# A change to a kernel

A Trainium2 kernel in Tile for eight cores. Each change is traced through the code before it is run; then its result is given, and at the end why.

## The inputs

From the reference program:

~~~python
D_MODEL = 1024
BATCH = 1
SEQ = 512
DEPTH = 2
CHUNK = 64
N_MIXERS = 4
Q_BLOCK = 128
EPS = 1e-6
SUBLN_EPS = 1e-5
NEG = -1e30
N_BUCKETS = 32
MAX_DISTANCE = 128
N_ATT_HEADS = 8
DA_HEADS = N_ATT_HEADS
DA_DIM = D_MODEL // (2 * DA_HEADS)
DA_VDIM = 2 * DA_DIM
CONV_WIDTH = 31
SA_HEADS = N_ATT_HEADS
SA_DIM = D_MODEL // SA_HEADS
SA_LATENT = 256
IDX_HEADS = 8
IDX_DIM = 64
TOPK_MAX = 256
SA_QBLOCK = 64
SA_IN = D_MODEL + SA_LATENT + IDX_HEADS * IDX_DIM + IDX_DIM + IDX_HEADS
SG_CHUNK = 128
SG_WIDTH = 2 * D_MODEL
SG_GROUPS = 8
FFN_DIM = 2816
FFN_CONV = 3
kernel_name = "hybrid_streaming_interleaved_trunk"
~~~

The reference program's inputs, by name, type and shape, before any split over the cores:

~~~text
x: bfloat16 [1, 512, 1024]
c: bfloat16 [1, 1024]
rel_table: bfloat16 [32, 8]
ada_w: bfloat16 [2, 1024, 6144]
ada_b: bfloat16 [2, 6144]
norm_g: bfloat16 [2, 2, 1024]
final_g: bfloat16 [1024]
da_w_in: bfloat16 [1, 1024, 3072]
da_lam: bfloat16 [1, 4, 64]
da_subln_g: bfloat16 [1, 128]
da_w_out: bfloat16 [1, 1024, 1024]
cv_w_pw1: bfloat16 [1, 1024, 2048]
cv_b_pw1: bfloat16 [1, 2048]
cv_w_dw: bfloat16 [1, 31, 1024]
cv_b_dw: bfloat16 [1, 1024]
cv_ln_g: bfloat16 [1, 1024]
cv_ln_b: bfloat16 [1, 1024]
cv_w_pw2: bfloat16 [1, 1024, 1024]
cv_b_pw2: bfloat16 [1, 1024]
sa_w_in: bfloat16 [0, 1024, 1864]
sa_kv_g: bfloat16 [0, 256]
sa_w_uk: bfloat16 [0, 256, 8, 128]
sa_w_uv: bfloat16 [0, 256, 8, 128]
sa_w_out: bfloat16 [0, 1024, 1024]
sg_w_in: bfloat16 [0, 1024, 4096]
sg_b_in: bfloat16 [0, 4096]
sg_ln_g: bfloat16 [0, 2048]
sg_ln_b: bfloat16 [0, 2048]
sg_w_s: bfloat16 [0, 8, 128, 128]
sg_b_s: bfloat16 [0, 8, 128]
sg_w_out: bfloat16 [0, 2048, 1024]
sg_b_out: bfloat16 [0, 1024]
ff_w_up: bfloat16 [2, 1024, 5632]
ff_w_dw: bfloat16 [2, 3, 5632]
ff_b_dw: bfloat16 [2, 5632]
ff_w_down: bfloat16 [2, 2816, 1024]
~~~

## The kernel

This version passes the check below.

~~~python
import numpy as np
import concourse.bass as bass
from concourse import mybir
BF = mybir.dt.bfloat16
F32 = mybir.dt.float32
I32 = mybir.dt.int32
F16 = mybir.dt.float16
ACTF = mybir.ActivationFunctionType
OP = mybir.AluOpType
AX = mybir.AxisListType
GROUPS = [list(range(8))]
NEG = -1e30
LAM0 = 0.2
MW = (128, 128, 96)
def input_shard_spec():
    e = ("core_a", "core_b", "hbm")
    return {
        "rel_table": (None, e),
        "ff_w_down": (None, e, None),
        "cv_w_dw": (None, None, e),
        "cv_b_dw": (None, e),
    }
def _onehot():
    rel = np.arange(-511, 129)
    n = np.abs(rel)
    large = np.full_like(n, 8)
    for i, t in enumerate((12, 16, 23, 32, 46, 64, 91)):
        large = np.where(n >= t, 9 + i, large)
    b = np.where(n < 8, n, large) + np.where(rel > 0, 16, 0)
    oh = np.zeros((32, 640), np.float32)
    oh[b, np.arange(640)] = 1.0
    return oh
RS = 0.38420359
def kernel(tc, ins, outs):
    import ml_dtypes
    nc = tc.nc
    out = outs[0]
    pid = nc.sync.partition_id()
    oh_dram = nc.inline_tensor(_onehot().astype(ml_dtypes.bfloat16), name="bucket_onehot")
    fv_dram = nc.dram_tensor("fv_scratch", [1, 640], BF)
    eng = {mybir.EngineType.PE, mybir.EngineType.Activation, mybir.EngineType.DVE, mybir.EngineType.SP, mybir.EngineType.Pool}
    with tc.sbuf_pool(name="wp", bufs=1) as wp, tc.sbuf_pool(name="work", bufs=2) as sp, \
            tc.psum_pool(name="ps", bufs=5) as pp, tc.psum_pool(name="po", bufs=1) as pop, \
            tc.psum_pool(name="pb", bufs=2) as pbp, tc.manual_schedule(engines=eng):
        def load(dst, src):
            nc.sync.dma_start(out=dst, in_=src)
        def psum():
            return pp.tile([128, 512], F32, name="ps")
        def psumb(dt=BF):
            return pbp.tile([128, 1024], dt, name="pb")
        def bc(ap, n):
            return ap.unsqueeze(2).to_broadcast([ap.shape[0], ap.shape[1], n])
        def bck(ap):
            return ap.unsqueeze(1).to_broadcast([128, 8, ap.shape[1]])
        V_AB, V_NG, NV1 = 0, 12, 44
        abrow = wp.tile([12, 128], BF, name="abrow")
        ngrow = wp.tile([32, 128], BF, name="ngrow")
        crow = wp.tile([8, 128], BF, name="crow")
        load(crow[:], ins["c"][0].rearrange("(k p) -> k p", p=128))
        xt = wp.tile([128, 4, 1024], BF, name="xt")
        def load_x(i):
            load(xt[:, i], ins["x"][0, 128 * i:128 * i + 128])
        load_x(0)
        load_x(1)
        ada = [wp.tile([128, 8, 3, 256], BF, name=f"ada{l}") for l in range(2)]
        def load_ada(l, jj, k0):
            load(ada[l][:, k0:k0 + 4, jj, :],
                 ins["ada_w"][l, 128 * k0:128 * k0 + 512, bass.ds(pid * 256 + 2048 * jj, 256)]
                 .rearrange("(k p) c -> p k c", p=128))
        for k0 in (0, 4):
            load_ada(0, 0, k0)
        for a in range(2):
            load(abrow[6 * a:6 * a + 6],
                 ins["ada_b"][:, :].rearrange("l (j q) -> (l j) q", j=3)[:, bass.ds(pid * 256 + 128 * a, 128)])
        tabc = wp.tile([32, 1], BF, name="tabc")
        oh = wp.tile([32, 640], BF, name="oh")
        win = wp.tile([128, 3, 8, 128], BF, name="win")
        def load_win(j, k0):
            load(win[:, j, k0:k0 + 4, :],
                 ins["da_w_in"][0, 128 * k0:128 * k0 + 512, bass.ds(pid * 128 + 1024 * j, 128)]
                 .rearrange("(k p) c -> p k c", p=128))
        load_win(0, 0)
        load_win(0, 4)
        load_win(1, 0)
        V_FG, V_LG, V_LB, V_PB2, V_BD, V_B1, NV2 = 0, 8, 16, 24, 32, 33, 35
        vrow2 = wp.tile([NV2, 128], BF, name="vrow2")
        sgrow = wp.tile([1, 128], BF, name="sgrow")
        lamr = wp.tile([128, 4, 64], BF, name="lamr")
        xo_row = wp.tile([64, 1024], BF, name="xo_row")
        drow = wp.tile([8, 2, 352], BF, name="drow")
        cwr = wp.tile([31, 128], BF, name="cwr")
        bm = wp.tile([128, 512], BF, name="bm")
        wout = wp.tile([128, 8, 1024], BF, name="wout")
        def load_bm():
            load(bm[:], bass.AP(fv_dram, 0, [[1, 128], [1, 512]]))
        def load_rest0():
            small = [(vrow2[V_BD:V_BD + 1], ins["cv_b_dw"][:, :]), (cwr[:], ins["cv_w_dw"][0])]
            for off, nm in ((V_FG, "final_g"), (V_LG, "cv_ln_g"), (V_LB, "cv_ln_b"), (V_PB2, "cv_b_pw2")):
                src = ins[nm][:] if nm == "final_g" else ins[nm][0]
                small.append((vrow2[off:off + 8], src.rearrange("(k p) -> k p", p=128)))
            for i in range(2):
                small.append((vrow2[V_B1 + i:V_B1 + i + 1], ins["cv_b_pw1"][:, bass.ds(pid * 128 + 1024 * i, 128)]))
            for l in range(2):
                for g in range(2):
                    small.append((drow[3 * l:3 * l + 3, g], ins["ff_w_dw"][l, :, bass.ds(pid * 352 + 2816 * g, 352)]))
                    small.append((drow[6 + l:7 + l, g], ins["ff_b_dw"][l:l + 1, bass.ds(pid * 352 + 2816 * g, 352)]))
            small = small[-8:] + small[:-8]
            def one():
                if small:
                    load(*small.pop(0))
            for jj in (1, 2):
                for k0 in (0, 4):
                    load_ada(0, jj, k0)
                    one()
            for r in range(8):
                load(wout[:, r], ins["da_w_out"][0, 128 * r:128 * r + 128])
                one()
                if r in (1, 3):
                    h = r // 2
                    load(xo_row[32 * h:32 * h + 32], ins["x"][0, bass.ds(pid * 32 + 256 * h, 32), :])
            while small:
                one()
            return small
        wup, wdn = [], []
        def ff_loads(l):
            up = wp.tile([128, 8, 2, 352], BF, name=f"wup{l}", tag=("wup0", "wout")[l])
            dn = wp.tile([128, 3, 1024], BF, name=f"wdn{l}", tag=("wdn0", "win")[l])
            wup.append(up)
            wdn.append(dn)
            res = []
            for k in range(0, 8, 2):
                for g in range(2):
                    res.append((up[0:1, k, g, 0:2], up[:, k:k + 2, g],
                                ins["ff_w_up"][l, 128 * k:128 * k + 256, bass.ds(pid * 352 + 2816 * g, 352)]
                                .rearrange("(k p) c -> p k c", p=128)))
            for m in range(3):
                res.append((dn[0:1, m, 0:2], dn[:MW[m], m], ins["ff_w_down"][l, 128 * m:128 * m + MW[m]]))
            return res
        def pw2_loads():
            return [(pw2[0:1, r, 0:2], pw2[:, r], ins["cv_w_pw2"][0, 128 * r:128 * r + 128]) for r in range(8)]
        def batch(loads, n):
            nc.vector.memset(loads[0][0], 0.0)
            for _ in range(n):
                _, d, s_ = loads.pop(0)
                load(d, s_)
        pw1 = wp.tile([128, 8, 2, 128], BF, name="pw1")
        pw2 = wp.tile([128, 8, 1024], BF, name="pw2")
        def load_rest1():
            nc.vector.memset(ada[1][0:1, 0, 0, 0:2], 0.0)
            for jj in range(3):
                for k0 in (0, 4):
                    load_ada(1, jj, k0)
        def load_pw1():
            nc.vector.memset(pw1[0:1, 0, 0, 0:2], 0.0)
            for g in range(2):
                load(pw1[:, :, g], ins["cv_w_pw1"][0, :, bass.ds(pid * 128 + 1024 * g, 128)].rearrange("(k p) c -> p k c", p=128))
        warm = wp.tile([128, 256], BF, name="warm")
        nc.vector.memset(warm[:], 0.0)
        ident = wp.tile([128, 128], BF, name="ident")
        nc.gpsimd.memset(ident[:], 0.0)
        nc.gpsimd.affine_select(out=ident[:], in_=ident[:], compare_op=OP.not_equal, fill=1.0, base=0,
                                pattern=[[-1, 128]], channel_multiplier=1)
        identf = wp.tile([128, 128], F32, name="identf")
        nc.vector.tensor_copy(identf[:], ident[:])
        identh = wp.tile([128, 128], F16, name="identh")
        nc.vector.tensor_copy(identh[:], ident[:])
        nc.gpsimd.dma_start(out=tabc[:], in_=ins["rel_table"][:, :])
        nc.gpsimd.dma_start(out=oh[:], in_=oh_dram[:, :])
        nc.gpsimd.dma_start(out=ngrow[:], in_=ins["norm_g"][:, :, :].rearrange("l n (k p) -> (l n k) p", p=128))
        nc.gpsimd.dma_start(out=lamr[:], in_=ins["da_lam"][0].partition_broadcast(128))
        nc.gpsimd.dma_start(out=sgrow[:], in_=ins["da_subln_g"][:, :])
        anti = wp.tile([128, 128], BF, name="anti")
        nc.gpsimd.memset(anti[:], 0.0)
        nc.gpsimd.affine_select(out=anti[:], in_=anti[:], compare_op=OP.not_equal, fill=1.0, base=-127,
                                pattern=[[1, 128]], channel_multiplier=1)
        ones = wp.tile([128, 128], BF, name="ones")
        nc.vector.memset(ones[:], 1.0 / 1024.0)
        e_hi = float(np.float32(1024e-6).astype(ml_dtypes.bfloat16))
        e_lo = float(np.float32(1024e-6 - e_hi).astype(ml_dtypes.bfloat16))
        epsr = wp.tile([128, 32], BF, name="epsr")
        nc.vector.memset(epsr[:], 0.0)
        nc.vector.memset(epsr[0:1, :], e_hi)
        nc.vector.memset(epsr[32:33, :], e_lo)
        mhalf = wp.tile([128, 2], F32, name="mhalf")
        nc.vector.memset(mhalf[:], -0.5)
        def rpow(ms):
            r = sp.tile([128, 2], F32, name="rpow")
            nc.gpsimd.tensor_tensor(out=r[:], in0=ms, in1=mhalf[:], op=OP.pow)
            return r
        def warm_pe(n):
            if n == 0:
                return
            ps = psum()
            for _ in range(n):
                nc.tensor.matmul(ps[:, 0:256], warm[:, 0:128], warm[:], start=True, stop=True)
        warm_pe(7)
        pv = psumb()
        nc.tensor.transpose(pv[:, 0:8], crow[:], ident[:8, :8])
        cT = wp.tile([128, 8], F32, name="cT")
        nc.vector.tensor_copy(cT[:], pv[:, 0:8])
        cth = wp.tile([128, 8], F32, name="cth")
        nc.scalar.activation(cth[:], cT[:], ACTF.Tanh, scale=0.5)
        nc.vector.scalar_tensor_tensor(out=cth[:], in0=cth[:], scalar=1.0, in1=cT[:], op0=OP.add, op1=OP.mult)
        cact = wp.tile([128, 8], F16, name="cact")
        nc.vector.tensor_scalar(out=cact[:], in0=cth[:], scalar1=0.5, scalar2=None, op0=OP.mult)
        warm_pe(10)
        vT = wp.tile([128, NV1], F32, name="vT")
        def ab_cols():
            pv = psumb()
            nc.tensor.transpose(pv[:, 0:12], abrow[:], ident[:12, :12])
            nc.vector.tensor_copy(vT[:, 0:12], pv[:, 0:12])
        def ng_cols():
            pv = psumb()
            nc.tensor.transpose(pv[:, 0:32], ngrow[:], ident[:32, :32])
            nc.vector.tensor_scalar(out=vT[:, V_NG:NV1], in0=pv[:, 0:32], scalar1=RS, scalar2=None, op0=OP.mult)
        mods = {}
        def allgather(mine, every, pat, stream):
            with tc.collective(replica_groups=GROUPS, shared_outs=[every], sems=1, stream=stream) as cc:
                (r,) = cc.sems
                inc = cc.remote_dma_broadcast_einops(every, mine, remote_sem=r, repeat=pat)
                cc.wait_inc(r, inc, acquire=[every])
        cur = []
        def send_in(cc, sems, mine, every, **pat):
            incs = [cc.remote_dma_broadcast_einops(e, m, remote_sem=r, **pat) for r, m, e in zip(sems, mine, every)]
            for r, i, e in zip(sems, incs, every):
                cc.wait_inc(r, i, acquire=[e])
        class shared:
            def __init__(self, outs, n, stream):
                self.cm = tc.collective(replica_groups=GROUPS, shared_outs=outs, sems=n, stream=stream)
            def __enter__(self):
                cc = self.cm.__enter__()
                cur.append((cc, list(cc.sems)))
            def __exit__(self, *a):
                cur.pop()
                return self.cm.__exit__(*a)
        def allgather2(mine, every, pat, stream):
            n = len(mine)
            if cur:
                cc, sems = cur[-1]
                send_in(cc, [sems.pop(0) for _ in range(n)], mine, every, repeat=pat)
                return
            with tc.collective(replica_groups=GROUPS, shared_outs=every, sems=n, stream=stream) as cc:
                send_in(cc, cc.sems, mine, every, repeat=pat)
        def alltoall(mine, every, pat, stream):
            if cur:
                cc, sems = cur[-1]
                send_in(cc, [sems.pop(0)], [mine], [every], rearrange=pat)
                return
            with tc.collective(replica_groups=GROUPS, shared_outs=[every], sems=1, stream=stream) as cc:
                (r,) = cc.sems
                inc = cc.remote_dma_broadcast_einops(every, mine, remote_sem=r, rearrange=pat)
                cc.wait_inc(r, inc, acquire=[every])
        def ada_part(l, jjs, tag):
            n = len(jjs)
            ps = psum()
            for i, jj in enumerate(jjs):
                for a in range(2):
                    c0 = 2 * i + a
                    for k in range(8):
                        nc.tensor.matmul(ps[:, c0:c0 + 1], ada[l][:, k, jj, 128 * a:128 * a + 128], cact[:, k:k + 1],
                                         start=(k == 0), stop=(k == 7))
            return lambda: ada_send(l, jjs, tag, ps)
        def ada_send(l, jjs, tag, ps):
            n = len(jjs)
            mine = wp.tile([128, n, 2], F32, name=f"am{tag}")
            bias = vT[:, V_AB:V_AB + 12].rearrange("p (a x) -> p x a", a=2)[:, 3 * l + jjs[0]:3 * l + jjs[0] + n]
            nc.vector.tensor_tensor(out=mine[:], in0=ps[:, 0:2 * n].rearrange("p (j c) -> p j c", c=2), in1=bias, op=OP.add)
            ev = wp.tile([128, n, 16], F32, name=f"ae{tag}")
            allgather(mine[:], ev[:].rearrange("p j (r c) -> p j r c", c=2), "R p j c -> S p j R c", "ada")
            for i, jj in enumerate(jjs):
                mods[(l, 2 * jj)] = ev[:, i, 0:8]
                mods[(l, 2 * jj + 1)] = ev[:, i, 8:16]
        def gain(l, which):
            sc = mods[(l, 1 if which == 0 else 4)]
            a = wp.tile([128, 8], F32, name=f"gain{l}{which}")
            o = V_NG + (l * 2 + which) * 8
            nc.vector.scalar_tensor_tensor(out=a[:], in0=sc, scalar=1.0, in1=vT[:, o:o + 8], op0=OP.add, op1=OP.mult)
            return a[:]
        def rsq_steps(ms, n):
            y0 = sp.tile([128, n], F32, name=f"rs_y{n}")
            t = sp.tile([128, n], F32, name=f"rs_t{n}")
            v = sp.tile([128, n], F32, name=f"rs_v{n}")
            stt = nc.vector.scalar_tensor_tensor
            tt = nc.vector.tensor_tensor
            return v, [
                lambda: nc.vector.tensor_scalar(out=y0[:].bitcast(I32), in0=ms.bitcast(I32), scalar1=-0.5, scalar2=1597403007.0,
                                                op0=OP.mult, op1=OP.add),
                lambda: tt(out=t[:], in0=y0[:], in1=y0[:], op=OP.mult),
                lambda: tt(out=t[:], in0=t[:], in1=ms, op=OP.mult),
                lambda: stt(out=v[:], in0=t[:], scalar=-3.30390914, in1=t[:], op0=OP.add, op1=OP.mult),
                lambda: stt(out=v[:], in0=v[:], scalar=4.90667284, in1=y0[:], op0=OP.add, op1=OP.mult),
            ]
        def run(steps, fill=None):
            for st in steps:
                st()
                if fill:
                    fill.pop(0)()
            while fill:
                fill.pop(0)()
        def rsq(ms, n, fill=None):
            v, steps = rsq_steps(ms, n)
            run(steps[:1])
            run(steps[1:], fill)
            return v
        xo = [wp.tile([128, 8, 32], F32, name=f"xo{h}") for h in range(2)]
        def new_ht(nm):
            t = [wp.tile([128, 8, 258], F16, name=f"ht{nm}{h}", tag=f"ht{h}", bufs=2) for h in range(2)]
            nc.gpsimd.memset(t[0][:, :, 0:2], 0.0)
            return t
        xsq = {}
        def x_sq_a(h):
            ssq = wp.tile([128, 2], F32, name=f"xssq{h}")
            xsq[h] = ssq
            scr = sp.tile([128, 1024], BF, name="xscr", bufs=2)
            nc.scalar.activation(scr[:], xt[:, 2 * h], ACTF.Square, accum_out=ssq[:, 0:1])
            scr2 = sp.tile([128, 1024], BF, name="xscr", bufs=2)
            nc.vector.scalar_tensor_tensor(out=scr2[:], in0=xt[:, 2 * h + 1], scalar=1.0, in1=xt[:, 2 * h + 1],
                                           op0=OP.mult, op1=OP.mult, accum_out=ssq[:, 1:2])
        def x_sq_p():
            ssq = wp.tile([128, 2], F32, name="xssq1")
            xsq[1] = ssq
            scr = sp.tile([128, 1024], BF, name="xscr", bufs=2)
            nc.scalar.activation(scr[:], xt[:, 2], ACTF.Square, accum_out=ssq[:, 0:1])
        def x_sq_d():
            scr2 = sp.tile([128, 1024], BF, name="xscr", bufs=2)
            nc.vector.scalar_tensor_tensor(out=scr2[:], in0=xt[:, 3], scalar=1.0, in1=xt[:, 3],
                                           op0=OP.mult, op1=OP.mult, accum_out=xsq[1][:, 1:2])
        def x_sq_b(h, fill=()):
            ms = wp.tile([128, 2], F32, name=f"xms{h}")
            nc.vector.tensor_scalar(out=ms[:], in0=xsq[h][:], scalar1=1.0 / 1024, scalar2=1e-6, op0=OP.mult, op1=OP.add)
            r = rpow(ms[:])
            for f in fill:
                f()
            dgr = wp.tile([128, 2, 128], F16, name=f"dgr{h}")
            for i in range(2):
                nc.vector.tensor_scalar(out=dgr[:, i], in0=identh[:], scalar1=r[:, i:i + 1], scalar2=1.0 / RS,
                                        op0=OP.mult, op1=OP.mult)
            return dgr
        def x_tr(h, dgr):
            pss = []
            for kk in range(4):
                ps = psum()
                for k in range(2):
                    for i in range(2):
                        nc.tensor.matmul(ps[:, 256 * k + 128 * i:256 * k + 128 * i + 128],
                                         xt[:, 2 * h + i, 128 * (2 * kk + k):128 * (2 * kk + k) + 128], dgr[:, i],
                                         start=True, stop=True)
                pss.append(ps)
            return pss
        def x_ev(h, pss, ht, a1, s1, Ks=(0, 1, 2, 3, 4, 5, 6, 7)):
            for K in Ks:
                src = pss[K // 2][:, 256 * (K % 2):256 * (K % 2) + 256]
                dst = ht[h][:, K, 2:258]
                if K // 2 % 2 == 0:
                    nc.vector.tensor_scalar(out=dst, in0=src, scalar1=a1[:, K:K + 1], scalar2=s1[:, K:K + 1], op0=OP.mult, op1=OP.add)
                else:
                    nc.scalar.activation(dst, src, ACTF.Identity, bias=s1[:, K:K + 1], scale=a1[:, K:K + 1])
        qT = wp.tile([128, 512], F16, name="qT")
        kT = wp.tile([128, 512], F16, name="kT")
        vv = wp.tile([128, 4, 128], BF, name="vv")
        def qkv(h, ht, parts="qkv"):
            ht, o = ht[h], 2
            if "q" in parts:
                pq = psum()
                for k in range(8):
                    nc.tensor.matmul(pq[:, 0:256], win[:, 0, k], ht[:, k, o:o + 256], start=(k == 0), stop=(k == 7))
                nc.vector.tensor_scalar(out=qT[:, 256 * h:256 * h + 256], in0=pq[:, 0:256], scalar1=0.125, scalar2=None, op0=OP.mult)
            if "k" in parts:
                pk = psum()
                for k in range(8):
                    nc.tensor.matmul(pk[:, 0:256], win[:, 1, k], ht[:, k, o:o + 256], start=(k == 0), stop=(k == 7))
                nc.scalar.copy(kT[:, 256 * h:256 * h + 256], pk[:, 0:256])
            if "v" in parts:
                pvv = psum()
                for i in range(2):
                    for k in range(8):
                        nc.tensor.matmul(pvv[:, 128 * i:128 * i + 128], ht[:, k, o + 128 * i:o + 128 * i + 128], win[:, 2, k],
                                         start=(k == 0), stop=(k == 7))
                nc.scalar.copy(vv[:, 2 * h:2 * h + 2].rearrange("p a b -> p (a b)"), pvv[:, 0:256])
        oT = [wp.tile([128, 256], BF, name=f"oT{h}") for h in range(2)]
        oR = [wp.tile([128, 8, 32], BF, name=f"oR{h}") for h in range(2)]
        att = {}
        opsum = {}
        def lg(i):
            w = 128 * (i + 1)
            ps = [psum()[:, 0:w], psum()[:, 0:w]]
            for m in range(2):
                nc.tensor.matmul(ps[m], anti[:], bm[:, 384 - 128 * i:512], start=True, stop=False)
                nc.tensor.matmul(ps[m], qT[64 * m:64 * m + 64, 128 * i:128 * i + 128], kT[64 * m:64 * m + 64, 0:w],
                                 start=False, stop=True)
            sm = sp.tile([128, 2], F32, name="sm")
            nm = sp.tile([128, 2], F32, name="nm")
            es = []
            for m in range(2):
                nc.vector.tensor_reduce(out=nm[:, m:m + 1], in_=ps[m], axis=AX.X, op=OP.max, negate=True)
                e = sp.tile([128, 512], F16, name=f"e{m}")
                nc.scalar.activation(e[:, 0:w], ps[m], ACTF.Exp, bias=nm[:, m:m + 1], accum_out=sm[:, m:m + 1])
                es.append(e)
            att[i] = (es, sm)
        def sm2_parts(i):
            w = 128 * (i + 1)
            es, sm = att[i]
            st = {}
            def a():
                rs = sp.tile([128, 2], F32, name="rs")
                st["rs"] = rs
                nc.vector.reciprocal(rs[:], sm[:])
            def b():
                rs = st["rs"]
                nc.vector.tensor_tensor(out=rs[:, 1:2], in0=rs[:, 1:2], in1=nlam[:], op=OP.mult)
                p1 = sp.tile([128, 512], F16, name="p1")
                st["p1"] = p1
                nc.vector.tensor_scalar(out=p1[:, 0:w], in0=es[0][:, 0:w], scalar1=rs[:, 0:1], scalar2=None, op0=OP.mult)
            def c():
                p = sp.tile([128, 512], F16, name="p")
                nc.vector.scalar_tensor_tensor(out=p[:, 0:w], in0=es[1][:, 0:w], scalar=st["rs"][:, 1:2], in1=st["p1"][:, 0:w],
                                               op0=OP.mult, op1=OP.add)
                att[i] = p
            return [a, b, c]
        def sm2(i):
            for f in sm2_parts(i):
                f()
        def tp(i, wn=0):
            h, ii = i // 2, i % 2
            w = 128 * (i + 1)
            p = att[i]
            if ii == 0:
                opsum[h] = (pop.tile([128, 512], F32, name="po"), sp.tile([128, 2], F32, name="ossq"))
            ops, ossq = opsum[h]
            pb = psumb(F16)
            for kb in range(i + 1):
                nc.tensor.transpose(pb[:, 128 * kb:128 * kb + 128], p[:, 128 * kb:128 * kb + 128], identh[:])
            pT = sp.tile([128, 512], F16, name="pT")
            nc.scalar.copy(pT[:, 0:w], pb[:, 0:w])
            warm_pe(wn)
            for kb in range(i + 1):
                nc.tensor.matmul(ops[:, 128 * ii:128 * ii + 128], pT[:, 128 * kb:128 * kb + 128], vv[:, kb],
                                 start=(kb == 0), stop=(kb == i))
            scr = sp.tile([128, 128], BF, name="oscr")
            nc.scalar.activation(scr[:], ops[:, 128 * ii:128 * ii + 128], ACTF.Square, accum_out=ossq[:, ii:ii + 1])
        def subln(h, fill=None):
            ops, ossq = opsum[h]
            ms = sp.tile([128, 2], F32, name="oms")
            nc.vector.tensor_scalar(out=ms[:], in0=ossq[:], scalar1=1.0 / 128, scalar2=1e-5, op0=OP.mult, op1=OP.add)
            r = rpow(ms[:])
            for f in fill or ():
                f()
            on = sp.tile([128, 2, 128], F16, name="on")
            for ii in range(2):
                nc.vector.tensor_scalar(out=on[:, ii], in0=ops[:, 128 * ii:128 * ii + 128], scalar1=r[:, ii:ii + 1],
                                        scalar2=1.0 / RS, op0=OP.mult, op1=OP.mult)
            att["on"] = on
        def o_send(h):
            on = att["on"]
            pb = psumb(F16)
            for ii in range(2):
                nc.tensor.transpose(pb[:, 128 * ii:128 * ii + 128], on[:, ii], identh[:])
            nc.vector.tensor_scalar(out=oT[h][:], in0=pb[:, 0:256], scalar1=sg8[:, 0:1], scalar2=None, op0=OP.mult)
            alltoall(oT[h][:].rearrange("p (s j) -> p s j", s=8), oR[h][:], "R p S j -> S p R j", f"s{h}")
        def proj_tok(w, rhs, g, h):
            proj_ev(proj_mm(w, rhs), g, h)
        def proj_mm(w, rhs):
            ps = psum()
            for m in range(8):
                for r in range(8):
                    nc.tensor.matmul(ps[:, 32 * m:32 * m + 32], w[:, r, 128 * m:128 * m + 128], rhs[:, r],
                                     start=(r == 0), stop=(r == 7))
            return ps
        def proj_ev(ps, g, h):
            t = sp.tile([128, 8, 32], F32, name="rt")
            nc.vector.tensor_tensor(out=t[:], in0=ps[:, 0:256].rearrange("p (m j) -> p m j", m=8), in1=bc(g, 32), op=OP.mult)
            nc.vector.tensor_tensor(out=xo[h][:], in0=xo[h][:], in1=t[:], op=OP.add)
        nst = {}
        def norm_a(h, a):
            xa = sp.tile([128, 8, 32], F32, name="xa")
            nc.gpsimd.tensor_tensor(out=xa[:], in0=xo[h][:], in1=bc(a, 32), op=OP.mult)
            sq = sp.tile([128, 8, 32], BF, name="sq")
            nc.scalar.activation(sq[:], xo[h][:], ACTF.Square)
            nst[h] = (xa, sq)
        def norm_steps(h, s, dt=F16):
            xa, sq = nst[h]
            ps = psum()
            nc.tensor.matmul(ps[:, 0:32], ones[:], epsr[:], start=True, stop=False)
            for k in range(8):
                nc.tensor.matmul(ps[:, 0:32], ones[:], sq[:, k], start=False, stop=(k == 7))
            r, steps = rsq_steps(ps[:, 0:32], 32)
            dst = sp.tile([128, 8, 32], dt, name="hm")
            if s is None:
                steps.append(lambda: nc.vector.tensor_tensor(out=dst[:], in0=xa[:], in1=bck(r[:]), op=OP.mult))
            else:
                steps.append(lambda: nc.vector.tensor_tensor(out=xa[:], in0=xa[:], in1=bck(r[:]), op=OP.mult))
                steps.append(lambda: nc.vector.tensor_tensor(out=dst[:], in0=xa[:], in1=bc(s, 32), op=OP.add))
            return dst, steps
        def norm_b(h, s, name, dt=F16, fill=None):
            dst, steps = norm_steps(h, s, dt)
            run(steps[:1])
            run(steps[1:], fill)
            return dst
        def gather(h, s, ht, name, fill=None):
            run(gather_steps(h, s, ht, name), fill)
        def ht_halves(ht, h):
            return [ht[h][:, k:k + 4, 2:258].rearrange("p k (r j) -> p k r j", r=8) for k in (0, 4)]
        def gather_steps(h, s, ht, name):
            hm, steps = norm_steps(h, s)
            def send():
                if h == 1 and name != "B":
                    nc.gpsimd.tensor_copy(ht[1][:, :, 0:2], ht[0][:, :, 256:258])
                allgather2([hm[:, k:k + 4] for k in (0, 4)], ht_halves(ht, h),
                           "R p k j -> S p k R j", f"s{h}")
            return steps + [send]
        dT = wp.tile([128, 6, 8], F32, name="dT")
        cvs = {}
        def up(h, l, ht, q, defer=False):
            m, g = q // 2, q % 2
            mw = MW[m]
            if q == 0:
                cvs[("hid", h)] = wp.tile([128, 3, 256], BF, name=f"hid{h}")
            ps = psum()
            for k in range(8):
                nc.tensor.matmul(ps[:mw, 0:258], wup[l][:, k, g, 128 * m:128 * m + mw], ht[h][:, k, :],
                                 start=(k == 0), stop=(k == 7))
            t = sp.tile([128, 256], F32, name=f"cvt{g}")
            nc.scalar.activation(t[:mw], ps[:mw, 2:258], ACTF.Identity, bias=dT[:mw, q, 6 + l:7 + l],
                                 scale=dT[:mw, q, 3 * l + 2:3 * l + 3])
            def f1():
                nc.vector.scalar_tensor_tensor(out=t[:mw], in0=ps[:mw, 1:257], scalar=dT[:mw, q, 3 * l + 1:3 * l + 2],
                                               in1=t[:mw], op0=OP.mult, op1=OP.add)
            def f2():
                o = sp.tile([128, 256], BF, name=f"cvo{g}")
                nc.vector.scalar_tensor_tensor(out=o[:mw], in0=ps[:mw, 0:256], scalar=dT[:mw, q, 3 * l:3 * l + 1],
                                               in1=t[:mw], op0=OP.mult, op1=OP.add)
                cvs[(h, q)] = o
            if defer:
                return [f1, f2]
            f1()
            f2()
        def silu(h, m):
            mw = MW[m]
            sg = sp.tile([128, 256], BF, name="sg")
            nc.scalar.activation(sg[:mw], cvs[(h, 2 * m)][:mw], ACTF.Silu)
            cvs[("sg", h)] = sg
        def hmul(h, m):
            mw = MW[m]
            nc.vector.tensor_tensor(out=cvs[("hid", h)][:mw, m], in0=cvs[("sg", h)][:mw], in1=cvs[(h, 2 * m + 1)][:mw], op=OP.mult)
        def down(h, l, g, part):
            hid = cvs[("hid", h)]
            if part == 0:
                cvs[("dn", h)] = [psum() for _ in range(4)]
                for m in range(8):
                    for kt in range(2):
                        nc.tensor.matmul(cvs[("dn", h)][m // 2][:, 256 * (m % 2):256 * (m % 2) + 256],
                                         wdn[l][:MW[kt], kt, 128 * m:128 * m + 128], hid[:MW[kt], kt],
                                         start=(kt == 0 and m % 2 == 0), stop=False)
                return
            pds = [wp.tile([128, 4, 256], BF, name=f"pd{h}{i}") for i in range(2)]
            rvs = cvs[("rv", h)]
            if cur:
                cc, sems = cur[-1]
                down_ev(cc, sems, h, l, g, pds, rvs)
                return
            with tc.collective(replica_groups=GROUPS, shared_outs=[rvs[0][:], rvs[1][:]], sems=2, stream=f"s{h}") as cc:
                down_ev(cc, list(cc.sems), h, l, g, pds, rvs)
        def new_rv(l, h):
            rvs = [wp.tile([128, 8, 128], BF, name=f"rv{l}{h}{i}", tag=f"rv{h}{i}") for i in range(2)]
            cvs[("rv", h)] = rvs
            return [r[:] for r in rvs]
        def down_ev(cc, sems, h, l, g, pds, rvs):
            hid = cvs[("hid", h)]
            for m in range(8):
                ps = cvs[("dn", h)][m // 2][:, 256 * (m % 2):256 * (m % 2) + 256]
                if m % 2 == 0:
                    for b in range(2):
                        nc.tensor.matmul(cvs[("dn", h)][m // 2][:, 256 * b:256 * b + 256],
                                         wdn[l][:MW[2], 2, 128 * (m + b):128 * (m + b) + 128],
                                         hid[:MW[2], 2], start=False, stop=(b == 1))
                dst = pds[m // 4][:, m % 4, :]
                if m // 2 % 2 == 0:
                    nc.vector.tensor_scalar(out=dst, in0=ps, scalar1=g[:, m:m + 1], scalar2=None, op0=OP.mult)
                else:
                    nc.scalar.activation(dst, ps, ACTF.Copy, scale=g[:, m:m + 1])
                if m % 4 == 3:
                    i = m // 4
                    send_in(cc, [sems.pop(0)], [pds[i][:].rearrange("p m (s j) -> p m s j", s=8)],
                            [rvs[i][:].rearrange("p r (m j) -> p r m j", m=4)], rearrange="R p m S j -> S p R m j")
        def sum_rv(h, a):
            rvs = cvs[("rv", h)]
            ps = psum()
            for i in range(2):
                for r in range(8):
                    nc.tensor.matmul(ps[:, 128 * i:128 * i + 128], ident[:], rvs[i][:, r], start=(r == 0), stop=(r == 7))
            nc.vector.tensor_tensor(out=xo[h][:], in0=ps[:, 0:256].rearrange("p (m j) -> p m j", m=8), in1=xo[h][:], op=OP.add)
            if a is not None:
                norm_a(h, a)
        def ups(h, l, ht, ms, flush=True):
            for m in ms:
                up(h, l, ht, 2 * m)
                if ("pend", h) in cvs:
                    hmul(h, cvs.pop(("pend", h)))
                up(h, l, ht, 2 * m + 1)
                silu(h, m)
                cvs[("pend", h)] = m
            if flush:
                hmul(h, cvs.pop(("pend", h)))
        gb = wp.tile([128, 542], BF, name="gb")
        cR = [wp.tile([128, 8, 32], BF, name=f"cR{h}") for h in range(2)]
        def conf_up(h, ht, mid=None):
            ht, o = ht[h], 2
            pa, pg = psum(), psum()
            for k in range(8):
                nc.tensor.matmul(pg[:, 0:256], pw1[:, k, 1], ht[:, k, o:o + 256], start=(k == 0), stop=(k == 7))
            if mid:
                mid()
            for k in range(8):
                nc.tensor.matmul(pa[:, 0:256], pw1[:, k, 0], ht[:, k, o:o + 256], start=(k == 0), stop=(k == 7))
            t = sp.tile([128, 256], F32, name="glt", tag="cvt0")
            nc.scalar.activation(t[:], pg[:, 0:256], ACTF.Tanh, bias=bgh[:, 0:1], scale=0.5)
            av = sp.tile([128, 256], F32, name="gla", tag="cvt1")
            return [
                lambda: nc.vector.tensor_scalar(out=av[:], in0=pa[:, 0:256], scalar1=vT2[:, V_B1:V_B1 + 1], scalar2=None, op0=OP.add),
                lambda: nc.vector.scalar_tensor_tensor(out=gb[:, 30 + 256 * h:286 + 256 * h], in0=t[:], scalar=1.0, in1=av[:],
                                                       op0=OP.add, op1=OP.mult),
            ]
        def conv(h, t0, t1):
            if t0 == 0:
                cvs[("pc", h)] = pop.tile([128, 512], F32, name="po")
            pc = cvs[("pc", h)]
            for tap in range(t0, t1):
                nc.tensor.matmul(pc[:, 0:256], dg[:, tap], gb[:, 256 * h + tap:256 * h + tap + 256], start=(tap == 0), stop=(tap == 30))
            if t1 < 31:
                return
            cb = wp.tile([128, 256], BF, name=f"cb{h}")
            nc.vector.tensor_scalar(out=cb[:], in0=pc[:, 0:256], scalar1=vT2[:, V_BD:V_BD + 1], scalar2=None, op0=OP.add)
            alltoall(cb[:].rearrange("p (s j) -> p s j", s=8), cR[h][:], "R p S j -> S p R j", f"s{h}")
        def add_pbg(h):
            nc.vector.tensor_tensor(out=xo[h][:], in0=xo[h][:], in1=bc(pbg[:], 32), op=OP.add)
        def ln_mm(h):
            sq = sp.tile([128, 8, 32], BF, name="sq")
            nc.scalar.activation(sq[:], cR[h][:], ACTF.Square)
            ps = psum()
            for k in range(8):
                nc.tensor.matmul(ps[:, 0:32], ones[:], cR[h][:, k], start=(k == 0), stop=(k == 7))
            for k in range(8):
                nc.tensor.matmul(ps[:, 32:64], ones[:], sq[:, k], start=(k == 0), stop=(k == 7))
            cvs[("ln", h)] = ps
        def ln(h, fill=None):
            ps = cvs[("ln", h)]
            m2 = sp.tile([128, 32], F32, name="mu")
            nc.scalar.activation(m2[:], ps[:, 0:32], ACTF.Square)
            xc = sp.tile([128, 8, 32], F32, name="xc")
            nc.vector.tensor_tensor(out=xc[:], in0=cR[h][:], in1=bck(ps[:, 0:32]), op=OP.subtract)
            xg = sp.tile([128, 8, 32], F32, name="xa")
            nc.gpsimd.tensor_tensor(out=xg[:], in0=xc[:], in1=bc(vT2[:, V_LG:V_LG + 8], 32), op=OP.mult)
            va = sp.tile([128, 32], F32, name="va")
            nc.vector.scalar_tensor_tensor(out=va[:], in0=ps[:, 32:64], scalar=1e-6, in1=m2[:], op0=OP.add, op1=OP.subtract)
            nc.vector.tensor_scalar(out=va[:], in0=va[:], scalar1=1e-6, scalar2=None, op0=OP.max)
            r = rsq(va[:], 32, fill)
            nc.vector.tensor_tensor(out=xg[:], in0=xg[:], in1=bck(r[:]), op=OP.mult)
            nc.vector.tensor_tensor(out=xg[:], in0=xg[:], in1=bc(vT2[:, V_LB:V_LB + 8], 32), op=OP.add)
            si = sp.tile([128, 8, 32], BF, name="si")
            nc.scalar.activation(si[:], xg[:], ACTF.Silu)
            cvs[("si", h)] = si
        def finish_steps(h):
            hf, steps = norm_steps(h, None, BF)
            cvs[("hf", h)] = hf
            return steps
        def finish_b(h):
            hf = cvs[("hf", h)]
            pb = psumb()
            for k in range(8):
                nc.tensor.transpose(pb[:32, 128 * k:128 * k + 128], hf[:, k], ident[:])
            fos = [wp.tile([32, 512], BF, name=f"fo{h}{i}") for i in range(2)]
            nc.vector.tensor_copy(fos[0][:], pb[:32, 0:512])
            nc.scalar.copy(fos[1][:], pb[:32, 512:1024])
            finish_c(h, fos)
        def finish_c(h, fos):
            frs = [wp.tile([32, 8, 512], BF, name=f"fr{h}{i}", tag=(("pw2", "pw1"), ("ada0", "ada1"))[h][i]) for i in range(2)]
            allgather2([f[:] for f in fos], [f[:] for f in frs], "R p f -> S p R f", f"s{h}")
            for i in range(2):
                nc.sync.dma_start(out=out[0, 256 * h:256 * h + 256, 512 * i:512 * i + 512].rearrange("(r j) c -> j r c", r=8),
                                  in_=frs[i][:])
        def finish_tok(h):
            sq = sp.tile([128, 8, 32], BF, name="sq")
            nc.scalar.activation(sq[:], xo[h][:], ACTF.Square)
            xg = sp.tile([128, 8, 32], F32, name="xa")
            nc.vector.tensor_tensor(out=xg[:], in0=xo[h][:], in1=bc(fg, 32), op=OP.mult)
            ps = psum()
            for k in range(8):
                nc.tensor.matmul(ps[:32, 0:1], sq[:, k], ones[:, 0:1], start=(k == 0), stop=(k == 7))
            pt = [psum(), psum()]
            for k in range(8):
                nc.tensor.transpose(pt[k // 4][:32, 128 * (k % 4):128 * (k % 4) + 128], xg[:, k], identf[:])
            ms = sp.tile([32, 1], F32, name="fms")
            nc.vector.tensor_scalar(out=ms[:], in0=ps[:32, 0:1], scalar1=1e-6, scalar2=None, op0=OP.add)
            r = sp.tile([32, 1], F32, name="fr_r")
            nc.gpsimd.tensor_tensor(out=r[:], in0=ms[:], in1=mhalf[:32, 0:1], op=OP.pow)
            rr = sp.tile([32, 1], F32, name="fr_s")
            nc.vector.tensor_scalar(out=rr[:], in0=r[:], scalar1=1.0 / RS, scalar2=None, op0=OP.mult)
            fos = [wp.tile([32, 512], BF, name=f"fo{h}{i}") for i in range(2)]
            nc.vector.tensor_scalar(out=fos[0][:], in0=pt[0][:32, :], scalar1=rr[:, 0:1], scalar2=None, op0=OP.mult)
            nc.scalar.activation(fos[1][:], pt[1][:32, :], ACTF.Copy, scale=rr[:, 0:1])
            finish_c(h, fos)
        ht0 = new_ht("0")
        fps, fps2 = psum(), pop.tile([128, 512], F32, name="po")
        nc.tensor.matmul(fps[0:1, 0:320], tabc[:], oh[:, 0:320], start=True, stop=True)
        nc.tensor.matmul(fps2[0:1, 0:320], tabc[:], oh[:, 320:640], start=True, stop=True)
        warm_pe(6)
        x_sq_a(0)
        fvr = wp.tile([1, 640], BF, name="fvr")
        nc.scalar.copy(fvr[:, 0:320], fps[0:1, 0:320])
        nc.scalar.copy(fvr[:, 320:640], fps2[0:1, 0:320])
        nc.scalar.dma_start(out=fv_dram[:, :], in_=fvr[:])
        send = ada_part(0, [0], "00")
        dgr0 = x_sq_b(0, [ab_cols, send, ng_cols])
        warm_pe(5)
        pss = x_tr(0, dgr0)
        nc.vector.memset(win[0:1, 1, 4, 0:2], 0.0)
        load_win(1, 4)
        load_bm()
        load_win(2, 0)
        load_win(2, 4)
        load_x(2)
        load_x(3)
        load_rest0()
        warm_pe(5)
        lp = wp.tile([128, 2, 64], F32, name="lp")
        nc.vector.tensor_tensor(out=lp[:], in0=lamr[:, 0:4:2, :], in1=lamr[:, 1:4:2, :], op=OP.mult)
        ls = wp.tile([128, 2], F32, name="ls")
        nc.vector.tensor_reduce(out=ls[:], in_=lp[:], axis=AX.X, op=OP.add)
        le = wp.tile([128, 2], F32, name="le")
        nc.scalar.activation(le[:], ls[:], ACTF.Exp)
        a1 = gain(0, 0)
        s1 = mods[(0, 0)]
        x_ev(0, pss, ht0, a1, s1)
        qkv(0, ht0, "qk")
        nlam = wp.tile([128, 1], F32, name="nlam")
        nc.vector.scalar_tensor_tensor(out=nlam[:], in0=le[:, 1:2], scalar=-LAM0, in1=le[:, 0:1], op0=OP.add, op1=OP.subtract)
        psg = psumb()
        nc.tensor.transpose(psg[:, 0:1], sgrow[:], ident[:1, :1])
        sg8 = wp.tile([128, 1], F32, name="sg8")
        nc.vector.tensor_scalar(out=sg8[:], in0=psg[:, 0:1], scalar1=(1.0 - LAM0) * RS, scalar2=None, op0=OP.mult)
        nc.vector.memset(bm[64:128, 448:512], NEG)
        lg(0)
        x_sq_p()
        qkv(0, ht0, "v")
        x_sq_d()
        sm2(0)
        lg(1)
        tp(0, 6)
        dgr1 = x_sq_b(1, sm2_parts(1))
        warm_pe(6)
        pss = x_tr(1, dgr1)
        x_ev(1, pss, ht0, a1, s1, (0, 1, 2, 3))
        tp(1)
        x_ev(1, pss, ht0, a1, s1, (4, 5, 6, 7))
        subln(0)
        pb = psumb()
        for k in range(8):
            nc.tensor.transpose(pb[:, 64 * k:64 * k + 64], xo_row[:, 128 * k:128 * k + 128], ident[:64, :64])
        for h in range(2):
            nc.scalar.copy(xo[h][:], pb[:, 0:512].rearrange("p (k a j) -> p a k j", k=8, a=2)[:, h])
        qkv(1, ht0, "q")
        o_send(0)
        l_ff0 = ff_loads(0)
        batch(l_ff0, 8)
        qkv(1, ht0, "k")
        lg(2)
        send = ada_part(0, [1, 2], "01")
        send()
        lg(3)
        pv2 = psumb()
        nc.tensor.transpose(pv2[:, 0:NV2], vrow2[:], ident[:NV2, :NV2])
        nc.tensor.transpose(pv2[:, 64:95], cwr[:], ident[:31, :31])
        for m in range(3):
            for g in range(2):
                o = 128 + 8 * (2 * m + g)
                nc.tensor.transpose(pv2[:MW[m], o:o + 8], drow[:, g, 128 * m:128 * m + MW[m]], ident[:8, :8])
        g1 = mods[(0, 2)]
        a2 = gain(0, 1)
        pp0 = proj_mm(wout, oR[0])
        sm2(2)
        proj_ev(pp0, g1, 0)
        norm_a(0, a2)
        qkv(1, ht0, "v")
        sm2(3)
        htA = new_ht("A")
        steps = gather_steps(0, mods[(0, 3)], htA, "A")
        tp(2)
        cw = wp.tile([128, 31], BF, name="cw")
        nc.scalar.activation(cw[:], pv2[:, 64:95], ACTF.Copy, scale=0.5)
        dg = wp.tile([128, 31, 128], BF, name="dg", tag="xt")
        def dg_build(t0, t1):
            nc.gpsimd.tensor_tensor(out=dg[:, t0:t1], in0=ident[:].unsqueeze(1).to_broadcast([128, t1 - t0, 128]),
                                    in1=bc(cw[:, t0:t1], 128), op=OP.mult)
        run(steps)
        tp(3)
        tsil = sp.tile([128, 2], F32, name="tsil")
        nc.scalar.activation(tsil[:], warm[:, 0:2], ACTF.Silu)
        vT2 = wp.tile([128, NV2], F32, name="vT2")
        nc.scalar.activation(vT2[:, 0:16], pv2[:, 0:16], ACTF.Copy, scale=RS)
        nc.scalar.copy(vT2[:, 16:NV2], pv2[:, 16:NV2])
        bgh = wp.tile([128, 1], F32, name="bgh")
        nc.scalar.activation(bgh[:], vT2[:, V_B1 + 1:V_B1 + 2], ACTF.Copy, scale=0.5)
        nc.scalar.copy(dT[:, 0:4], pv2[:, 128:160].rearrange("p (a b) -> p a b", b=8))
        nc.scalar.copy(dT[:96, 4:6], pv2[:96, 160:176].rearrange("p (a b) -> p a b", b=8))
        subln(1)
        warm_pe(8)
        o_send(1)
        f = up(0, 0, htA, 0, defer=True)
        for t0 in range(0, 16, 4):
            dg_build(t0, t0 + 4)
        batch(l_ff0, 3)
        load_rest1()
        f[0]()
        f[1]()
        f = up(0, 0, htA, 1, defer=True)
        proj_tok(wout, oR[1], g1, 1)
        norm_a(1, a2)
        f[0]()
        f[1]()
        silu(0, 0)
        f = up(0, 0, htA, 2, defer=True)
        steps = gather_steps(1, mods[(0, 3)], htA, "A")
        f3 = up(0, 0, htA, 3, defer=True)
        run(steps, [lambda: hmul(0, 0)] + f + f3)
        load_pw1()
        silu(0, 1)
        up(0, 0, htA, 4)
        hmul(0, 1)
        up(0, 0, htA, 5)
        silu(0, 2)
        hmul(0, 2)
        send = ada_part(1, [0, 1, 2], "1")
        send()
        g2a = mods[(0, 5)]
        nc.vector.memset(gb[:, 0:30], 0.0)
        new_rv(0, 0)
        down(0, 0, g2a, 0)
        down(0, 0, g2a, 1)
        for t0 in range(16, 31, 4):
            dg_build(t0, min(31, t0 + 4))
        ups(1, 0, htA, [0], flush=False)
        l_pw2, l_ff1 = pw2_loads(), ff_loads(1)
        batch(l_pw2, 6)
        b1 = gain(1, 0)
        b2 = gain(1, 1)
        g1b = mods[(1, 2)]
        pbg = wp.tile([128, 8], F32, name="pbg")
        nc.vector.tensor_tensor(out=pbg[:], in0=g1b, in1=vT2[:, V_PB2:V_PB2 + 8], op=OP.mult)
        htB = new_ht("B")
        def ffn_tail(l, ht, a, g, mk, after2):
            up(1, l, ht, 2)
            hmul(1, cvs.pop(("pend", 1)))
            sum_rv(0, a)
            f3 = up(1, l, ht, 3, defer=True)
            steps = mk()
            f4 = up(1, l, ht, 4, defer=True)
            def f3b():
                f3[1]()
                silu(1, 1)
            run(steps, [f3[0], f3b, f4[0], f4[1], lambda: hmul(1, 1)])
            up(1, l, ht, 5)
            silu(1, 2)
            hmul(1, 2)
            down(1, l, g, 0)
            down(1, l, g, 1)
            after2()
        with shared(ht_halves(htB, 0) + new_rv(0, 1), 4, "s1"):
            ffn_tail(0, htA, b1, g2a, lambda: gather_steps(0, mods[(1, 0)], htB, "B"), lambda: add_pbg(0))
        run(conf_up(0, htB))
        batch(l_pw2, 2)
        batch(l_ff1, 3)
        with shared(ht_halves(htB, 1) + [cR[0][:]], 3, "s1"):
            sum_rv(1, b1)
            conv(0, 0, 6)
            gather(1, mods[(1, 0)], htB, "B")
            add_pbg(1)
            conv(0, 6, 31)
        warm_pe(2)
        f = conf_up(1, htB, mid=lambda: ln_mm(0))
        ln(0, f)
        batch(l_ff1, 5)
        conv(1, 0, 14)
        pp0 = proj_mm(pw2, cvs[("si", 0)])
        proj_ev(pp0, g1b, 0)
        norm_a(0, b2)
        conv(1, 14, 24)
        htC = new_ht("C")
        steps = gather_steps(0, mods[(1, 3)], htC, "C")
        conv(1, 24, 31)
        run(steps)
        batch(l_ff1, 3)
        warm_pe(8)
        ln_mm(1)
        ln(1)
        warm_pe(8)
        f0 = up(0, 1, htC, 0, defer=True)
        pp1 = proj_mm(pw2, cvs[("si", 1)])
        f0[0]()
        f0[1]()
        proj_ev(pp1, g1b, 1)
        silu(0, 0)
        norm_a(1, b2)
        f1 = up(0, 1, htC, 1, defer=True)
        steps = gather_steps(1, mods[(1, 3)], htC, "C")
        f2 = up(0, 1, htC, 2, defer=True)
        run(steps, [f1[0], f1[1], lambda: hmul(0, 0)])
        f2[0]()
        f2[1]()
        up(0, 1, htC, 3)
        silu(0, 1)
        cvs[("pend", 0)] = 1
        up(0, 1, htC, 4)
        hmul(0, cvs.pop(("pend", 0)))
        up(0, 1, htC, 5)
        silu(0, 2)
        fB = up(1, 1, htC, 0, defer=True)
        hmul(0, 2)
        fg = vT2[:, V_FG:V_FG + 8]
        g2b = mods[(1, 5)]
        new_rv(1, 0)
        down(0, 1, g2b, 0)
        fB[0]()
        fB[1]()
        down(0, 1, g2b, 1)
        up(1, 1, htC, 1)
        silu(1, 0)
        cvs[("pend", 1)] = 0
        new_rv(1, 1)
        ffn_tail(1, htC, fg, g2b, lambda: finish_steps(0), lambda: finish_b(0))
        warm_pe(15)
        sum_rv(1, None)
        finish_tok(1)
~~~

## The check

Each version is built for the chip and then run in the instruction-level simulator with its race detector on. The run must end, and the outputs must be finite and agree with the reference within bounds. A version can fail by a data race, a semaphore race, a deadlock, NaN or inf, wrong values, a read of memory that it has not written, or a refusal by the build. The simulator fills memory that was never written with NaN and refuses most reads of bytes that still belong to an earlier tile. Tile gives a tile its slot at its first write; tiles of one tag take their slots in the order in which the code first writes them, while other ready work may be reordered; a deadlock over slots is found when the kernel is built.

## Change 1, to the kernel above

~~~diff
--- before.py
+++ after.py
@@ -538,10 +538,10 @@
             mw = MW[m]
             sg = sp.tile([128, 256], BF, name="sg")
             nc.scalar.activation(sg[:mw], cvs[(h, 2 * m)][:mw], ACTF.Silu)
-            cvs[("sg", h)] = sg
-        def hmul(h, m):
+            cvs[("sg", h, m)] = sg
+        def hmul(h, m, pool=False):
             mw = MW[m]
-            nc.vector.tensor_tensor(out=cvs[("hid", h)][:mw, m], in0=cvs[("sg", h)][:mw], in1=cvs[(h, 2 * m + 1)][:mw], op=OP.mult)
+            (nc.gpsimd if pool else nc.vector).tensor_tensor(out=cvs[("hid", h)][:mw, m], in0=cvs[("sg", h, m)][:mw], in1=cvs[(h, 2 * m + 1)][:mw], op=OP.mult)
         def down(h, l, g, part):
             hid = cvs[("hid", h)]
             if part == 0:
@@ -646,13 +646,15 @@
             ps = cvs[("ln", h)]
             m2 = sp.tile([128, 32], F32, name="mu")
             nc.scalar.activation(m2[:], ps[:, 0:32], ACTF.Square)
+            va = sp.tile([128, 32], F32, name="va")
+            nc.vector.scalar_tensor_tensor(out=va[:], in0=ps[:, 32:64], scalar=1e-6, in1=m2[:], op0=OP.add, op1=OP.subtract)
             xc = sp.tile([128, 8, 32], F32, name="xc")
             nc.vector.tensor_tensor(out=xc[:], in0=cR[h][:], in1=bck(ps[:, 0:32]), op=OP.subtract)
             xg = sp.tile([128, 8, 32], F32, name="xa")
             nc.gpsimd.tensor_tensor(out=xg[:], in0=xc[:], in1=bc(vT2[:, V_LG:V_LG + 8], 32), op=OP.mult)
-            va = sp.tile([128, 32], F32, name="va")
-            nc.vector.scalar_tensor_tensor(out=va[:], in0=ps[:, 32:64], scalar=1e-6, in1=m2[:], op0=OP.add, op1=OP.subtract)
             nc.vector.tensor_scalar(out=va[:], in0=va[:], scalar1=1e-6, scalar2=None, op0=OP.max)
+            if fill:
+                fill.pop(0)()
             r = rsq(va[:], 32, fill)
             nc.vector.tensor_tensor(out=xg[:], in0=xg[:], in1=bck(r[:]), op=OP.mult)
             nc.vector.tensor_tensor(out=xg[:], in0=xg[:], in1=bc(vT2[:, V_LB:V_LB + 8], 32), op=OP.add)
@@ -758,15 +760,17 @@
             nc.tensor.transpose(pb[:, 64 * k:64 * k + 64], xo_row[:, 128 * k:128 * k + 128], ident[:64, :64])
         for h in range(2):
             nc.scalar.copy(xo[h][:], pb[:, 0:512].rearrange("p (k a j) -> p a k j", k=8, a=2)[:, h])
-        qkv(1, ht0, "q")
+        qkv(1, ht0, "qkv")
         o_send(0)
         l_ff0 = ff_loads(0)
         batch(l_ff0, 8)
-        qkv(1, ht0, "k")
         lg(2)
         send = ada_part(0, [1, 2], "01")
         send()
         lg(3)
+        g1 = mods[(0, 2)]
+        a2 = gain(0, 1)
+        pp0 = proj_mm(wout, oR[0])
         pv2 = psumb()
         nc.tensor.transpose(pv2[:, 0:NV2], vrow2[:], ident[:NV2, :NV2])
         nc.tensor.transpose(pv2[:, 64:95], cwr[:], ident[:31, :31])
@@ -774,17 +778,13 @@
             for g in range(2):
                 o = 128 + 8 * (2 * m + g)
                 nc.tensor.transpose(pv2[:MW[m], o:o + 8], drow[:, g, 128 * m:128 * m + MW[m]], ident[:8, :8])
-        g1 = mods[(0, 2)]
-        a2 = gain(0, 1)
-        pp0 = proj_mm(wout, oR[0])
         sm2(2)
         proj_ev(pp0, g1, 0)
         norm_a(0, a2)
-        qkv(1, ht0, "v")
+        tp(2)
         sm2(3)
         htA = new_ht("A")
         steps = gather_steps(0, mods[(0, 3)], htA, "A")
-        tp(2)
         cw = wp.tile([128, 31], BF, name="cw")
         nc.scalar.activation(cw[:], pv2[:, 64:95], ACTF.Copy, scale=0.5)
         dg = wp.tile([128, 31, 128], BF, name="dg", tag="xt")
@@ -821,11 +821,11 @@
         f = up(0, 0, htA, 2, defer=True)
         steps = gather_steps(1, mods[(0, 3)], htA, "A")
         f3 = up(0, 0, htA, 3, defer=True)
-        run(steps, [lambda: hmul(0, 0)] + f + f3)
+        run(steps, [lambda: hmul(0, 0, True)] + f + f3)
         load_pw1()
         silu(0, 1)
         up(0, 0, htA, 4)
-        hmul(0, 1)
+        hmul(0, 1, True)
         up(0, 0, htA, 5)
         silu(0, 2)
         hmul(0, 2)
@@ -850,17 +850,22 @@
         def ffn_tail(l, ht, a, g, mk, after2):
             up(1, l, ht, 2)
             hmul(1, cvs.pop(("pend", 1)))
-            sum_rv(0, a)
+            silu(1, 1)
+            sum_rv(0, None)
             f3 = up(1, l, ht, 3, defer=True)
+            norm_a(0, a)
+            f4 = up(1, l, ht, 4, defer=True)
             steps = mk()
-            f4 = up(1, l, ht, 4, defer=True)
-            def f3b():
-                f3[1]()
-                silu(1, 1)
-            run(steps, [f3[0], f3b, f4[0], f4[1], lambda: hmul(1, 1)])
-            up(1, l, ht, 5)
-            silu(1, 2)
-            hmul(1, 2)
+            f3[0]()
+            f3[1]()
+            f5 = up(1, l, ht, 5, defer=True)
+            def f4b():
+                f4[1]()
+                silu(1, 2)
+            def f5b():
+                f5[1]()
+                hmul(1, 2)
+            run(steps, [f4[0], f4b, lambda: hmul(1, 1), f5[0], f5b])
             down(1, l, g, 0)
             down(1, l, g, 1)
             after2()
@@ -903,14 +908,14 @@
         f1 = up(0, 1, htC, 1, defer=True)
         steps = gather_steps(1, mods[(1, 3)], htC, "C")
         f2 = up(0, 1, htC, 2, defer=True)
-        run(steps, [f1[0], f1[1], lambda: hmul(0, 0)])
+        run(steps, [f1[0], f1[1], lambda: hmul(0, 0, True)])
         f2[0]()
         f2[1]()
         up(0, 1, htC, 3)
         silu(0, 1)
         cvs[("pend", 0)] = 1
         up(0, 1, htC, 4)
-        hmul(0, cvs.pop(("pend", 0)))
+        hmul(0, cvs.pop(("pend", 0)), True)
         up(0, 1, htC, 5)
         silu(0, 2)
         fB = up(1, 1, htC, 0, defer=True)
~~~

### Trace

1. The diff in order.
   - `silu` stores under `("sg", h, m)`. `hmul` reads that key and gains `pool`, which moves the multiply to `nc.gpsimd` (tags `sg`, `cvo1`; tile `hid`).
   - `ln`: the first `va` operation moves before `xc`, and one `fill` item is popped before `rsq` (PSUM tile `ps`; tags `va`, `mu`).
   - `qkv(1, ht0, "qkv")` replaces three separate calls (three `ps` tiles; `qT`, `kT`, `vv`).
   - `g1`, `a2`, `pp0` move before the `pv2` transposes (`ps` and `pb` pools).
   - `tp(2)` moves before `sm2(3)` (`pb`, `po`, `pT`).
   - Four `hmul(0, ...)` calls go to Pool.
   - `ffn_tail` is reordered: `silu(1,1)` earlier, `norm_a` separate, `f4` before `mk()`, `f5` deferred.

2. The `sg` key. Every `hmul(h, m)` needs a preceding `silu(h, m)` of the same layer.
   - First half, layer 0: `silu(0,0)` precedes `run(steps, [lambda: hmul(0, 0, True)] + f + f3)`, `silu(0,1)` precedes `hmul(0, 1, True)`, and `silu(0,2)` precedes `hmul(0,2)`. Layer 1 has the same pairs.
   - For h=1, `ups` calls `silu(1,0)`, or the explicit call does. `silu(1,1)` and `silu(1,2)` are inside `ffn_tail`.
   - No other reader of `("sg", h)` remains. The new key is needed, because `silu(1,2)` now runs before `hmul(1,1)`; with the old key that multiply would have used the m=2 tile. It closes.

3. Is the Pool multiply legal? Operands are `hid` (BF, wp), `sg` (BF, sp) and `cvo1` (BF, sp), all in SBUF, 128 partitions, free size 256. The Trainium skill says GpSimd cannot touch PSUM; none of these is PSUM. `dg_build` already issues a BF `tensor_tensor` multiply on this engine. Only m=0 and m=1 go to Pool, so the 96-partition case stays on Vector. The arithmetic is one product rounded to BF. Closed.

4. Could Pool order make a cycle in layer 0?
   - `hmul(0,0,True)` stands after the first `rsq` step and before `send`, so Pool reaches it before the halo copy and any broadcast of that gather. It waits for ACT `silu(0,0)` and the DVE write of `cvs[(0,1)]`, both issued earlier.
   - The sends of `gather_steps(1)` wait on DVE steps. Among the fills between them, `f` and `f3` write `cvo0` (q=2) and `cvo1` (q=3). The `cvo1` tiles run q=1, 3, 5 over two slots, so q=3 needs no wait on q=1.
   - q=5 reuses q=1's slot and waits for Pool `hmul(0,0)`, which depends on nothing later.
   - `hmul(0,1,True)` follows `send` on Pool. Its inputs are `silu(0,1)` and q=3, and the send depends on `hm` and not on `hid`. Even if Pool waits there for the peers, each peer's send precedes its own second multiply.
   - `silu(0,2)` reuses `sg(0,0)`'s slot after Pool has read it. `silu(1,0)` reuses `sg(0,1)`'s. No edge returns.

5. Layer 1: `run(steps, [f1[0], f1[1], lambda: hmul(0, 0, True)])` writes q=1 before the multiply and has `send` after it. `hmul(0, cvs.pop(("pend", 0)), True)` follows `up(0,1,htC,4)`, with q=3 and `silu(0,1)` complete in program order. `up(...,5)` needs q=1's slot, freed by the first Pool multiply; `up(1,1,htC,1)` needs q=3's slot, freed by the second. `hid0` has one wp slot, and its layer-1 first write on Pool waits for layer-0 PE readers, which finished in `down(0,0,g2a,1)` far earlier. The PE reads in `down` then wait on Pool through Tile's tracked dependencies. Pool and Vector write different m columns of `hid`, so they do not overlap.

6. `ln`. `fill` is the two-item list from `conf_up`. Item 0 (`av`) is popped before `rsq`, and `run(steps[1:], fill)` pops item 1 after its first step, so `av` is written before `gb` reads it. `ln(1)` has `fill=None`, which the guard skips. The moved `va` needs `m2`, written by the ACT line just above, and `ps[:, 32:64]` from `ln_mm`. It has one PSUM tensor input. `va` is read by the max only after that. Same arithmetic.

7. `qkv(1, ht0, "qkv")`. The input `ht0[1]` is filled by both `x_ev(1, ...)` calls, which stand before. `x_tr(1)` holds four of five `ps` slots until those calls; their DVE and ACT reads precede the qkv evacuations on both queues, so `pk` and `pvv` get slots. `kT[256:512]` and `vv[:, 2:4]` do not overlap what `lg(0..1)` and `tp(0..1)` read. The two `pvv` groups are sequential in one bank, the first ended before the second clears bits, and the first group's data survives that clear, as the Trainium skill says only bits are cleared. `lg(2)` and `tp(2)` come later, so their sources exist.

8. `pp0` before `pv2`. `ps` tiles: lg(2) two, ada one, lg(3) two, `pp0` sixth. It takes a slot freed by lg(2)'s Exp and reduce, issued already. `pp0` reads `oR[0]`, filled by `o_send(0)`, whose DVE scale and send precede on their queues. `mods[(0,2)]` is set by `send()` before. Does the `pb` pool deadlock, since `pv2` lives through tp(2) and tp(3)? First-write order stays o_send, `pv2`, tp(2), tp(3), o_send(1). `pv2` keeps one slot; tp(2)'s tile frees the other by `nc.scalar.copy(pT...)`, and tp(3) can take it. The two ACT reads of `pv2` after tp(3) stand before o_send(1).

9. `tp(2)` before `sm2(3)`. `att[2]` is the `p` from `sm2(2)`, on DVE earlier. `po` has one slot, freed by DVE reads in `subln(0)`. `tp(2)`'s ACT copy sits behind `norm_a`'s Square, which waits for DVE `proj_ev`; that waits only for PE `pp0`. `sm2(3)` reads lg(3)'s `e` and `sm`, untouched. The norm matmuls follow tp(2) on PE. No cycle.

10. `ffn_tail` slots. `ps` in order: up q=2, sum_rv, q=3, q=4, norm, q=5. The sixth takes q=2's slot, evacuated by its `f2`. Then `down` part 0 takes four more: sum_rv (DVE add), q=3, q=4 and norm. All DVE readers precede `hmul(1,2)`, and none waits on `down`.
   - `cvt1`: q=1, 3, 5; q=5's ACT write takes q=1's slot, already read.
   - `cvt0`: q=2 then q=4, two slots.
   - `sg`: m=0 is freed by the popped `hmul`, m=1 and m=2 fill both slots.
   - `cvo1`: q=5 takes q=1's slot after `hmul(1,0)`.

11. `ffn_tail` order. `norm_a(0, a)` precedes `mk()`, so `nst[0]` is fresh; a stale `sq` would have been the danger, and the line order excludes it. `xo[0]` is updated by `sum_rv(0, None)` before. Fills: f4[0], f4b (writes q=4, then silu), `hmul(1,1)` reading q=3 and sg m=1, f5[0], f5b. Five fills fit eight gather steps or six finish steps. The gather's `send` pops two semaphores before `down_ev` pops two, matching the `shared` outputs. ACT's t for q=5 precedes `silu(1,2)` and waits only on PE.

12. Weighing. No stale operand, illegal operand or closed wait loop was found. The riskiest new access is Pool's `hmul(0,1,True)` queued after the gather send. It is closed by `send` depending on `hm` alone and by Tile tracking the `hid`, `sg` and `cvo1` accesses. The tight `pb` ordering around `pv2` keeps its tile sequence. The forecast is a pass, with some residue for builder behaviour around Pool and collectives.

Verdict before the run: it passes the check (chance of passing: 87 in 100).

### Result

The version passed the check.

## Why change 1 passed

A near version read memory that it had not written, or went out of bounds:

~~~text
concourse.bass_interp.WorkerFailure: Worker process crashed during simulation: 1 (exit code 1), 2 (exit code 1), 3 (exit code 1), 4 (exit code 1), 5 (exit code 1), 6 (exit code 1), 7 (exit code 1), 8 (exit code 1)
Worker 1 raised RuntimeError: Attempt to read data for sbuf tensor sg_1318 (id: 194) accessed memory that's potentially conflicting with
- sg_1200 (line 539, id: 170)
(The other workers' errors are in this exception's `raised`, and on stderr.)
~~~

From that version to this one:

~~~diff
--- before.py
+++ after.py
@@ -539,8 +539,8 @@
             sg = sp.tile([128, 256], BF, name="sg")
             nc.scalar.activation(sg[:mw], cvs[(h, 2 * m)][:mw], ACTF.Silu)
-            cvs[("sg", h)] = sg
+            cvs[("sg", h, m)] = sg
         def hmul(h, m, pool=False):
             mw = MW[m]
-            (nc.gpsimd if pool else nc.vector).tensor_tensor(out=cvs[("hid", h)][:mw, m], in0=cvs[("sg", h)][:mw], in1=cvs[(h, 2 * m + 1)][:mw], op=OP.mult)
+            (nc.gpsimd if pool else nc.vector).tensor_tensor(out=cvs[("hid", h)][:mw, m], in0=cvs[("sg", h, m)][:mw], in1=cvs[(h, 2 * m + 1)][:mw], op=OP.mult)
         def down(h, l, g, part):
             hid = cvs[("hid", h)]
~~~

The easiest place to break was the new `ffn_tail`. There `f4b` calls `silu(1, 2)`, and the next fill is `hmul(1, 1)`. `silu(1, 1)` ran much earlier. With one key per half, `cvs[("sg", h)] = sg` would point at the m=2 tile when `hmul(1, 1)` reads it. The line that prevents this is `cvs[("sg", h, m)] = sg`, read back as `cvs[("sg", h, m)][:mw]`.

The near version differs only in that key. `MW = (128, 128, 96)`, so `silu(1, 2)` writes 96 partitions, while `hmul(1, 1)` reads 128. Partitions 96 to 127 of the new tile were never written and still carry the earlier tile of that slot. With two `sg` slots, m=2 takes the slot of m=0. The message fits: `sg_1318` is read while conflicting with `sg_1200`. It names no instruction, but every other multiply stands before the next `silu` of its half, so the key changes the tile of `hmul(1, 1)` alone and the read is that one; the older tile is likely that of `silu(1, 0)`. The deciding rule is the check's: the simulator refuses most reads of bytes that still belong to an earlier tile.

In the kernel before the change one key sufficed, because `hmul(1, 1)` was the last fill and stood before `silu(1, 2)`. The other 96 partitions would have held the wrong factor too (not run).

On a chip. No chip run of this version is shown, and a pass in the simulator leaves that open.

The trace in hindsight. Step 2 decided it: it saw that the old key would hand `hmul(1,1)` the m=2 tile, though not that only 96 of its 128 partitions are written.

False steps:
- Step 8, "The two ACT reads of `pv2` after tp(3)": there are four, two into `vT2` and two into `dT`.
- Step 9, "waits only for PE `pp0`": `proj_ev` also reads `g1` and `xo[0]`.
- Step 11, "waits only on PE": q=5's `cvt1` write also needs q=1's slot, read by DVE.
- Step 12, "`send` depending on `hm` alone": for "A" it also copies `ht[0][:, :, 256:258]` on Pool.

The pass settles the doubt over `pb` order when the kernel is built, and the doubt over Pool beside the sends in the simulator only.

To carry over. When a multiply is moved past the next writer of its operand, check that the dictionary key names that one tile, and compare the partitions written (here 96) with those read (128).
